# A change to a kernel

A Trainium2 kernel in raw Bass. Each change is traced through the code before it is run; then its result is given, and at the end why.

## The inputs

From the reference program:

~~~python
D_MODEL = 2048
BATCH = 1
SEQ = 256
DEPTH = 1
D_MIX = D_MODEL
D_RWKV = D_MIX // 2
RWKV_HEAD = 64
RWKV_HEADS = D_RWKV // RWKV_HEAD
D_POOL = D_MIX - D_RWKV
POOL_WINDOWS = (2, 4, 8, 16)
N_POOL_GROUPS = len(POOL_WINDOWS)
POOL_GROUP = D_POOL // N_POOL_GROUPS
DECAY_LORA = max(32, int(round(1.8 * D_RWKV ** 0.5 / 32)) * 32)
AAA_LORA = max(32, int(round(1.8 * D_RWKV ** 0.5 / 32)) * 32)
GATE_LORA = max(32, int(round(0.6 * D_RWKV ** 0.8 / 32)) * 32)
RWKV_SPLITS = (D_RWKV, 2 * D_RWKV, 3 * D_RWKV, 3 * D_RWKV + DECAY_LORA, 3 * D_RWKV + DECAY_LORA + AAA_LORA)
N_RWKV_COLS = 3 * D_RWKV + DECAY_LORA + AAA_LORA + GATE_LORA
D_IN = N_RWKV_COLS + D_POOL
D_FF = ((8 * D_MODEL // 3 + 255) // 256) * 256
CONV_WIDTH = 3
N_MOD = 6
RMS_EPS = 1e-6
GN_EPS = 64e-5
L2_EPS = 1e-12
ROPE_THETA = 500000.0
NORM_EPS = 1e-6
BLOCK = 128
MAX_POS_OFFSET = 1024
MLA_HEADS = D_MODEL // 128
MLA_NOPE = 128
MLA_ROPE = 64
MLA_V = 128
MLA_QK = MLA_NOPE + MLA_ROPE
def setup_inputs(seed=0):
    out = dict(first_inputs(seed))
    for name, value in second_inputs(seed + 1).items():
        if name != "x":
            out[name + "_2"] = value
    return out
def setup_inputs(seed=0):
    import zlib
    import numpy as np
    out = dict(_drawn_inputs(seed))
    spreads = {}
    factors = {'b_ada': 3.097,
     'w2': 2.704,
     'a0': 4.572,
     'ln_x_w': 4.393,
     'ln_x_b': 8.0,
     'pool_b': 8.0,
     'conv_b': 8.0,
     'g_pre_2': 4.044,
     'g_post_2': 5.399,
     'g_kv_2': 8.0}
    for name, (base, spread) in spreads.items():
        noise = np.random.default_rng([zlib.crc32(name.encode()), seed]).standard_normal(out[name].shape)
        drawn = base * np.exp(spread * noise) if base else spread * noise
        out[name] = jnp.asarray(drawn.astype(out[name].dtype))
    for name, factor in factors.items():
        out[name] = (out[name] * factor).astype(out[name].dtype)
    return out
~~~

## The kernel

This version passes the check below. Parts that the changes do not touch are left out, as marked.

~~~python
from contextlib import ExitStack
import concourse.bass as bass
from concourse import mybir
F32 = mybir.dt.float32
F32R = mybir.dt.float32r
I32 = mybir.dt.int32
ACT = mybir.ActivationFunctionType
ALU = mybir.AluOpType
AX = mybir.AxisListType
P = 128
T = 256
D = 2048
DT = D // P
# ... lines 14 to 24 left out
for _name, _n in (("c", 16), ("c_2", 16), ("b_ada", 144), ("norm1_g", 16), ("mu", 27), ("w0", 8), ("a0", 8),
# ... lines 26 to 30 left out
class Book:
    def __init__(self):
        self.n = {}
    def up(self, name, k=1):
        self.n[name] = self.n.get(name, 0) + k
        return self.n[name]
    def at(self, name):
        return self.n.get(name, 0)
SLOTS = 4
UNIT, SLOT_OF, SLOT_BEFORE, WIDE, LANDED = {}, [], [], [], []
def lay_units():
# ... lines 42 to 44 left out
    for i in range(12):
        up = [("up", i, k) for k in range(8)] if i < 11 else []
        down = [("down", i - 1, s) for s in range(4)] if i else []
        keys += up + down
# ... lines 49 to 52 left out
    for n, key in enumerate(keys):
# ... lines 54 to 58 left out
        SLOT_OF.append(slot)
        SLOT_BEFORE.append(last.get(slot))
        WIDE.append(4 * (416, 512, 384)[key[2]] if key[0] == "in" else {("kv", 4): 1024}.get(key, 2048))
        landed[slot] += 32 if key[-1] == "qr" else 16
        LANDED.append(landed[slot])
# ... lines 64 to 79 left out
MIXED_AT = {p + 3: i for p, i in SCORES_AT.items()}
def attention_units():
    keys = []
    for half in range(2):
        for i in range(4):
            keys += [("mla", half, i, w) for w in ("qr", "q0", "q1", "kvb", "z0", "z1")]
        keys += [("proj", half, k) for k in range(8)]
    for w in ("qr", "q0", "q1"):
        keys.remove(("mla", 1, 0, w))
        keys.insert(keys.index(("proj", 0, 0)), ("mla", 1, 0, w))
    for k in range(2):
        keys.insert(keys.index(("proj", 1, 0)), ("gl", k))
    return keys
ATTENTION = attention_units()
def down_bank(i, s):
# ... lines 95 to 112 stand in the diff
    return behind
QUARTERS = quarter_loads()
def last_z_bank(half, i):
    return 2 if (half, i) == (1, 3) else 0
FIRST_PART, N_UNITS = lay_units()
def program(nc, xT_in, consts, att_consts, params, pos, w_ada, w_in, w2, a2, g2, pool_w, w_out, w_up, w_down,
            w_ada2, w_in2, w_kvb, w_mla, w_dil, w_o, out):
    ctx = ExitStack()
    with ctx:
        ctx.enter_context(nc.sbuf_tensor("arena", [P, (229344 - 16512) // 4 - 8], F32))
        def at(name, kb, shape, dt=F32):
            return nc.alloc_sbuf_tensor_at(name, shape, dt, offset=BASE + int(kb * KB))
        def sem(name):
            return ctx.enter_context(nc.semaphore(name))
        def sems(name, n):
# ... lines 128 to 134 left out
        AD = [at(f"ada{k}", 16 + 8 * k, [P, 2048]) for k in range(4)]
# ... lines 136 to 138 left out
        mod = at("mod", 92.5, [P, 9 * DT])
# ... lines 140 to 146 left out
        AH, AL = ACTS[:, :, 0, :], ACTS[:, :, 1, :]
# ... lines 148 to 194 left out
        rsty = at("rsty", W0 + 86, [P, T])
        rstx = at("rstx", 94.75, [P, T])
        ssum = at("ssum", W0 + 89, [P, T])
        sqx = [at(f"sqx{b}", W0 + place, [P, 4, T]) for b, place in enumerate((88, 72))]
        sqy = [at(f"sqy{b}", W0 + place, [P, 4, T]) for b, place in enumerate((92, 76))]
        sumx = at("sumx", W0 + 84, [P, T])
        sumy = at("sumy", W0 + 85, [P, T])
        gain = at("gain", W0 + 110, [P, DT])
        hf = at("hf", W0 + 90, [P, DT, T])
        hf2 = at("hf2", W0 + 40, [P, DT, T])
        HH = [at(f"hid_high{b}", W0 + place, [P, 4, T], F32R) for b, place in enumerate((32, 88))]
        HL = [at(f"hid_low{b}", W0 + place, [P, 4, T], F32R) for b, place in enumerate((36, 92))]
        dacc = at("dacc", W0 + 40, [P, 2, D])
        rawu = [at(f"rawu{b}", W0 + 56 + 1.125 * b, [P, T + 2]) for b in range(4)]
        cva = [at(f"cva{b}", W0 + 61 + b, [P, T]) for b in range(4)]
# ... lines 210 to 216 stand in the diff
        acc_g = [at("acc_g0", W0 + 106, [P, 2, T])[:, :, :], at("acc_g1", W0 + 99, [P, 10, T])[:, 0:10:9, :]]
        CB = [at(f"c_wide{k}", W0 + place, [P, DT, 32]) for k, place in enumerate((107.75, 107))]
        ROW = [at(f"mod_row{k}", W0 + place, [P, 512]) for k, place in enumerate((109.75, 109))]
        acc2 = [at(f"acc2{b}", W0 + place, [P, 512]) for b, place in enumerate((106, 108, 104))]
        BH = at("mix_high", W0 + 32, [P, 8, T], F32R)
        BL = at("mix_low", W0 + 40, [P, 8, T], F32R)
        Y = at("Y", W0 + 48, [P, DT, T])
        CKH = at("ckv_high", W0 + 64, [P, 4, T], F32R)
        CKL = at("ckv_low", W0 + 68, [P, 4, T], F32R)
        sgl = [at(f"sgl{b}", W0 + place, [P, 2, T]) for b, place in enumerate((86, 88, 106))]
        sgz = [at(f"sgz{b}", W0 + place, [P, 2, T]) for b, place in enumerate((64, 66, 106))]
        vd = at("vd", W0 + 68, [P, 3, 2, 512])
        ktn = at("ktn", W0 + 72, [P, 2, T])
        vv = at("vv", W0 + 74, [P, 2, 2, P])
        qn = at("qn", W0 + 76, [P, 2, T])
# ... lines 232 to 256 left out
        bank = [ctx.enter_context(nc.psum_tensor(f"bank{b}", [P, 512], F32)) for b in range(8)]
# ... lines 258 to 261 left out
        def pr(name, k=0, n=1):
            return par[:, PAR[name][0] + k:PAR[name][0] + k + n]
# ... lines 264 to 274 left out
        f_free = sem("f_free")
# ... lines 276 to 288 left out
        ada_free = sem("ada_free")
# ... lines 290 to 302 left out
        gate_sp = sem("gate_sp")
        out_landed = sem("out_landed")
        h_ready = sem("h_ready")
        sq_done = sem("sq_done")
        sums_ready = sem("sums_ready")
        out_ready = sem("out_ready")
        oo_scaled = sem("oo_scaled")
        half_taken = sem("half_taken")
        norms_ready = sem("norms_ready")
        keys_ready = sem("keys_ready")
        bonus_go = sem("bonus_go")
        bonus_ready = sem("bonus_ready")
        gains_ready = sem("gains_ready")
        gates_ready = sem("gates_ready")
        y_ready = sem("y_ready")
# ... lines 318 to 325 stand in the diff
            return 0 if t >= 8 else 1
        def mod_col(t):
            return 4 * (t // 2) + DT * (t % 2) if t < 8 else 4 * t
        freed = {}
        K_BANK, NK = (0, 1, 2, 3, 4, 5, 7), 7
        uses, use_of = [], {}
        def use(*key):
            use_of[key] = len(uses)
            uses.append(key)
        for tt in range(2):
            for hb in range(2):
                use(tt, "M1", hb)
            for k in range(2):
                for hb in range(2):
                    use(tt, "M24", hb, k)
# ... lines 341 to 372 left out
        def _(sp):
# ... lines 374 to 385 left out
            def ada_rows(w, first, quarters=range(4)):
                for s in quarters:
                    if B.at("ada") >= 4:
                        sp.wait_ge(a_free, B.at("ada") - 3)
# ... lines 390 to 392 left out
                    B.up("ada")
            def ada_quarter(w, first, q):
                k = B.up("adf") - 1
                if k >= 2:
                    sp.wait_ge(f_free, k - 1)
# ... lines 398 to 400 left out
            def first_turns(n):
                for _ in range(n):
                    k = B.up("adf") - 1
                    if k >= 2:
                        sp.wait_ge(f_free, k - 1)
                    t, eighth = divmod(k, 8)
                    block, turn = FIRST_TURNS[t]
                    src = (w_ada, w_ada2)[block][256 * eighth:256 * eighth + 256, 512 * turn:512 * turn + 512]
                    sp.dma_start(AE[k % 2][:, :].rearrange("p (j n) -> p j n", j=2),
                                 src.rearrange("(j p) n -> p j n", p=P)).then_inc(f_landed[k % 2], 16)
# ... lines 411 to 424 left out
                    ada_rows(w_ada, P * mod_col(t), (1,))
                    in_rows(t // 2, 2)
                    ada_rows(w_ada, P * mod_col(t), (2, 3))
            sp.wait_ge(a_free, 32)
            for k in range(2):
                load(("rkv", k), cols_of(w_in, P * k))
            sp.wait_ge(gate_pe, 1)
            sp.dma_start(w2a2[0:64, :], w2).then_inc(extra_landed, 16)
            sp.dma_start(w2a2[64:P, :], a2).then_inc(extra_landed, 16)
            sp.dma_start(g2a[:, :], g2[0:P, :]).then_inc(extra_landed, 16)
            sp.dma_start(g2b[0:32, :], g2[P:160, :]).then_inc(extra_landed, 16)
            sp.dma_start(pwt[:, :, :, :], pool_w.rearrange("g (k p) n -> p g k n", p=P)).then_inc(pw_landed, 16)
            for k in range(2, 24):
                load(("rkv", k), cols_of(w_in, P * k))
                if k == 5:
# ... lines 440 to 448 stand in the diff
            sp.wait_ge(ada_full, AFTER + 1)
            sp.dma_start(xT[:, :, :], xT_in.rearrange("(j p) t -> p j t", p=P)).then_inc(x_back, 16)
            ada_rows(w_ada, 2 * D + 512 * (N_EARLY - 9), (0, 1))
            sp.wait_ge(gate_sp, 1)
            for k in range(2):
                load(("w_out", k), cols_of(w_out, P * k))
            ada_rows(w_ada, 2 * D + 512 * (N_EARLY - 9), (2, 3))
            sp.wait_ge(a_free, 4 * N_EARLY - 2)
            load(("w_out", 2), cols_of(w_out, 2 * P))
            sp.wait_ge(a_free, 4 * N_EARLY)
            load(("w_out", 3), cols_of(w_out, 3 * P))
            sp.wait_ge(gate_sp, 2)
            sp.dma_start(con[:, C_BLK:C_BLK + C_ATT], att_consts).then_inc(extra_landed, 16)
            for k in range(4, 16):
                load(("w_out", k), cols_of(w_out, P * k))
            def ups(i, ks):
                for k in ks:
                    load(("up", i, k), cols_of(w_up, i * 512 + 5632 * (k % 2) + P * (k // 2)))
            def downs(i, ss):
                for s in ss:
                    load(("down", i, s), w_down[i * 512:i * 512 + 512, 512 * s:512 * s + 512], kt=4, cols=512)
# ... lines 470 to 472 left out
            def behind(*key):
                for k in QUARTERS.get(key, ()):
                    quarter(k // 4, k % 4)
            ups(0, range(4))
# ... lines 477 to 479 left out
            for k in range(4, 8):
                ups(0, (k,))
                behind("up", 0, k)
            for i in range(1, 11):
                for k in range(8):
                    ups(i, (k,))
                    behind("up", i, k)
                for s in range(4):
                    downs(i - 1, (s,))
                    behind("down", i - 1, s)
            downs(10, range(4))
# ... lines 491 to 501 left out
            for key in ATTENTION + [("gl", k) for k in range(2, 16)]:
# ... lines 503 to 515 left out
                elif w == "qr":
# ... lines 517 to 524 left out
                elif w[0] == "q":
# ... lines 526 to 528 left out
                if half or i:
                    gate_rows({"kvb": 2, "q0": 1, "q1": 1, "z0": 2, "z1": 2}.get(w, 0))
            for key in DILATED:
# ... lines 532 to 535 left out
                elif key[0] == "dil":
# ... lines 537 to 539 left out
                elif key[0] == "glz":
# ... lines 541 to 553 left out
        def _(pool):
            for k, credit in enumerate(bank_free + list(x_free.values()) + [ada_free]):
                pool.memset(small[:, 40 + k:41 + k], 0.0).then_inc(credit, 1)
            B = Book()
            def after(ins):
                ins.then_inc(pool_seq, 1)
                pool.wait_ge(pool_seq, B.up("pool_seq"))
            def summed(o, src, n, first=0):
                for j in range(n):
# ... lines 563 to 565 left out
                    elif j:
# ... lines 567 to 574 left out
                w, win, n = 1, WINDOWS[k // 2], 0
                cur = src
                while w < win:
                    after(pool.tensor_tensor(pa[n % 2][:, 16:272], cur[:, 16:272], cur[:, 16 - w:272 - w], ALU.add))
                    cur = pa[n % 2]
                    w, n = 2 * w, n + 1
                after(pool.tensor_scalar(ztmp[:, :], cur[:, 16:272], 1.0 / win, None, ALU.mult))
                after(pool.tensor_tensor(ztmp[:, 0:16], cur[:, 16:32], cc(C_INVC + 16 * (k // 2), 16), ALU.mult))
                pool.tensor_tensor(zp[:, k, :], ztmp[:, :], src[:, 16:272], ALU.subtract).then_inc(zp_ready, 1)
                pool.wait_ge(zp_ready, k + 1)
            k = 0
            for t, (block, _) in enumerate(FIRST_TURNS):
                for eighth in range(8):
                    pool.wait_ge(f_landed[k % 2], 16 * (k // 2 + 1))
                    for j in range(2):
# ... lines 590 to 599 stand in the diff
                    ins.then_inc(f_free, 1)
                    pool.wait_ge(f_free, k)
                pool.memset(small[:, 56:57], 0.0).then_inc(ada_sums, 1)
            pool.wait_ge(bonus_go, 1)
            for h in range(2):
                js = slice(4 * h, 4 * h + 4)
                after(pool.tensor_tensor(rk[h][:, :, :], rkv[:, js, :], rkv[:, 8 + 4 * h:12 + 4 * h, :], ALU.mult))
                pool.tensor_tensor(rk[h][:, :, :], rk[h][:, :, :], pr("r_k", 4 * h, 4).unsqueeze(2).broadcast_to([P, 4, T]),
                                   ALU.mult).then_inc(bonus_ready, 1)
            for k in range(4):
                u = use_of["bonus", k]
                pool.wait_ge(k_free[u % NK], u // NK + 1)
            for h in range(2):
                js = slice(4 * h, 4 * h + 4)
                after(pool.tensor_tensor(bon[:, js, :], bon[:, js, :], pr("ln_b", 4 * h, 4).unsqueeze(2).broadcast_to([P, 4, T]),
                                         ALU.add))
                after(pool.tensor_tensor(bon[:, js, :], bon[:, js, :], gg[:, js, :], ALU.mult))
                pool.tensor_tensor(gg[:, js, :], gg[:, js, :], pr("ln_w", 4 * h, 4).unsqueeze(2).broadcast_to([P, 4, T]),
# ... lines 618 to 630 left out
            for turn in range(N_LATE):
                acc = acc_g[turn % 2]
                if turn >= 2:
                    pool.wait_ge(ada_full, N_EARLY + 1 + N_FFN + turn - 1)
# ... lines 635 to 651 left out
        def _(pe):
# ... lines 653 to 659 left out
            def ada(*accs, n=4):
                pe.wait_ge(ada_sums, B.up("ada_sums", len(accs)))
                pe.wait_ge(ada_free, B.up("ada_free"))
                for k, acc in enumerate(accs):
                    for m in range(n):
                        part = acc[:, m * P:m * P + P] if len(acc.shape) == 2 else acc[:, m // 2, m % 2 * P:m % 2 * P + P]
                        mm = pe.matmul(bank[6][:, n * k + m:n * k + m + 1], part, cc(C_ONES, 1), start=True, stop=True)
                mm.then_inc(ada_full, 1)
            def mod_piece():
# ... lines 669 to 676 left out
                if q == 0:
                    pe.wait_ge(ada_free, B.up("ada_free"))
# ... lines 679 to 774 left out
            def in_units(q, c):
# ... lines 776 to 786 left out
                for b, m, col, cols in (((0, 0, 0, P), (0, 1, P, P), (1, 0, 288, P), (1, 1, 256, 32)),
                                        ((2, 0, 0, P), (2, 1, P, P), (3, 0, 2 * P, P), (3, 1, 3 * P, P)),
                                        ((5, 0, 0, P), (5, 1, P, P), (7, 0, 2 * P, P)))[c]:
                    ns = slice(col, col + cols)
# ... lines 791 to 850 left out
            for k in range(24):
                if k == 1:
                    second_stage()
                elif k == 8:
# ... lines 855 to 857 left out
                elif k == 10:
                    pe.wait_ge(zp_ready, 8)
                    pooled((3,))
                elif k == 18:
# ... lines 862 to 864 left out
                elif k == 20:
# ... lines 866 to 891 left out
            for tt in range(2):
# ... lines 893 to 971 left out
                for c in range(2):
# ... lines 973 to 996 left out
                          True, False)
                    mod_piece()
                    for hb in range(2):
                        in_sbuf(tt, "Z", c, hb)
                        o = k_bank(tt, "U", c, hb)
                        for j in range(RT):
                            mm = pe.matmul(o[rows, CH * j:CH * j + CH], XT[rows, hb, j, :], Z[rows, hb, j, :],
                                           start=True, stop=True)
                        k_done(mm)
                    mod_piece()
                    for hb in range(2):
                        in_sbuf(tt, "U", c, hb)
                    k_done(pairs(os, lambda j, hb: TOK["B"][rows, j, half[hb]], lambda j, hb: U[rows, hb, j, :],
                                 False, True))
                    k_done(pairs(oy, lambda j, hb: U[rows, hb, j, :], lambda j, hb: M24[rows, hb, j, 1, :],
# ... lines 1012 to 1018 stand in the diff
            block_sums("mean", lambda k: rkv[:, 16 + 2 * k:18 + 2 * k, :])
            for p in range(2):
                mod_piece()
            o = k_bank("var")
            for k in range(4):
                pe.wait_ge(act_to_pe, B.up("act_to_pe"))
                mm = token_sums(o, tmp1, (2 * k, 2 * k + 1))
            k_done(mm)
            mod_piece()
            pe.wait_ge(norms_ready, B.up("norms_ready"))
            for k in range(4):
                k_done(spread(k_bank("varb", k), k))
            for p in range(5):
                mod_piece()
            pe.wait_ge(high_done, UNIT["w_out", 0] + 1)
# ... lines 1034 to 1036 left out
            for n, j in enumerate((8, 9, 10, 11, 12, 13, 14, 15, 0, 1, 2, 3, 4, 5, 6, 7)):
                if n == 0:
                    pe.wait_ge(y_ready, 1)
                elif n >= 8 and j % 2 == 0:
# ... lines 1041 to 1059 left out
            def down(i, s):
                n = UNIT["down", i, s]
# ... lines 1062 to 1064 left out
                freed["down", s] = B.at(f"x_free{b}") + 1
# ... lines 1066 to 1068 left out
                if i == 9:
                    freed["sums", s] = freed["down", s]
# ... lines 1071 to 1097 left out
            for i in range(12):
                if i == 0:
                    tiled([("up", 0, k) for k in range(3)], 0)
                    std(("up", 0, 3), 3)
                elif i < 11:
                    for k in range(4):
                        paired(("up", i, k), k)
                if i < 11:
                    for k in range(4, 8):
                        paired(("up", i, k), k % 4)
                if i == 11:
                    for s in range(3):
                        sums_turned(s)
                if i:
                    for s in range(4):
# ... lines 1113 to 1119 stand in the diff
                pe.matmul(o[:, 0:T], cc(C_ONES), sqy[0][:, j, :], start=j == 0, stop=False, skip_group_check=True)
            ox = x_bank(7)
            for j in range(4):
                pe.matmul(ox[:, 0:T], cc(C_ONES), sqx[0][:, j, :], start=j == 0, stop=False, skip_group_check=True)
            pe.wait_ge(sums_ready, 3)
            x_done(tile_sums(o[:, 0:T], sumy, sqy[1], 4, 28, False))
            pe.wait_ge(act_to_pe, B.up("act_to_pe"))
            x_done(tile_sums(ox[:, 0:T], sumx, sqx[1], 4, None, False))
            tiled([("kv", k) for k in range(3)], DT)
            std(("kv", 3), 3)
            begin(UNIT["kv", 4], 0)
            wh, wl = w_parts(UNIT["kv", 4], 16, 64)
            for j in range(16):
                mm = three(bank[0][0:64, 0:T], wh[:, j], wl[:, j], AH[:, j, :], AL[:, j, :], j == 0, j == 15)
            mm.then_inc(unit_done, 1)
# ... lines 1135 to 1161 left out
            for half in range(2):
                for i in range(4):
                    if 4 * half + i != 4:
                        opening(half, i, i > 0)
                    if 4 * half + i in (3, 4, 6):
                        ada(acc_g[(3, 4, 6).index(4 * half + i) % 2])
# ... lines 1168 to 1211 left out
                for k in range(8):
                    proj8(("proj", half, k), k % 4, 4 * half + 4)
                    if half and k == 2:
                        ada(acc_g[1])
            for k in range(2, 16):
                paired(("gl", k), k % 4)
            for p, key in enumerate(DILATED):
                if key[0] == "dv":
                    values(key, 2 * (key[2] % 2))
                elif key[0] == "dil":
                    paired(key, key[2] % 4)
                elif key[0] == "glz":
# ... lines 1224 to 1264 left out
        def _(act):
# ... lines 1266 to 1282 left out
            def mod_piece(k=1):
                for _ in range(k):
# ... lines 1285 to 1288 left out
                    elif q == 4:
                        act.wait_ge(ada_full, t + 1 + (t >= AFTER))
                        col = mod_col(t)
                        act.activation(mod[:, col:col + 4], bank[6][:, 0:4], ACT.Copy).then_inc(ada_free, 1)
# ... lines 1293 to 1303 left out
            def h_high(shift, hf):
                for j in range(DT):
                    from_dve()
                    act.activation(AH[:, j, :], hf[:, j, :], ACT.Identity, bias=mod[:, shift + j:shift + j + 1])\
# ... lines 1308 to 1346 left out
            def second_stage():
                n = 0
                for j in range(RT):
                    xw()
                    b = XB[n % 3]
                    act.activation(sg[:, j, :], bank[b][:, 0:T], ACT.Sigmoid, bias=pr("w0", j))
                    act.activation(aa[:, j, :], bank[b][:, T:2 * T], ACT.Sigmoid, bias=pr("a0", j)).then_inc(x_free[b], 1)
# ... lines 1354 to 1360 left out
            for k in range(24):
# ... lines 1362 to 1369 left out
                elif k == 18:
                    xw()
                    act.activation(hn[:, :, :], bank[5][:, 0:2 * DT], ACT.Sqrt).then_inc(x_free[5], 1)
                elif k == 21:
# ... lines 1374 to 1425 left out
            for k in range(4):
# ... lines 1427 to 1431 left out
                elif k == 2:
# ... lines 1433 to 1449 left out
            for i in range(12):
                for k in range(8):
                    if i < 11:
                        ahead(UNIT["up", i, k] + 2)
                    else:
                        ahead(UNIT["down", 9, k] + 2)
# ... lines 1456 to 1460 left out
                        act.activation(rawu[k % 2][:, 2:T + 2], bank[k % 4][:, 0:T], ACT.Copy)\
                            .then_inc(bank_free[k % 4] if i == 0 and k < 4 else half_taken, 1)
                    if k % 2 == 0 and (k or i):
                        finish(i)
                    if k == 7 and 0 < i < 10:
                        for s in range(4):
                            ahead(UNIT["down", i - 1, s] + 2)
                    if k == 1 and i == 11:
                        break
            for s in range(4):
                ahead(UNIT["down", 9, s] + 2)
            act.activation(gain[:, :], pr("norm_f", 0, DT), ACT.Square).then_inc(act_seq, 1)
            act.wait_ge(act_seq, B.up("act_seq"))
            act.activation(gain[:, :], gain[:, :], ACT.Sqrt, bias=eps[:, 0:1]).then_inc(act_seq, 1)
            act.wait_ge(act_seq, B.up("act_seq"))
# ... lines 1476 to 1482 stand in the diff
                    act.activation(cosM[:, :], tang[:, 0, :], ACT.Sin)
                    act.activation(cosD[:, :], tang[:, 1, :], ACT.Sin).then_inc(act_to_dve, 1)
                    sqrt_table()
                if s > 1:
                    ahead(UNIT["kv", s - 2])
                    act.wait_ge(sums_ready, s)
                x, y = sqx[s % 2], sqy[s % 2]
                for m in range(2):
                    if m == 0:
                        act.wait_ge(bank_free[s], freed[UNIT["down", 10, s]])
                    else:
                        act.wait_ge(x_free[down_bank(10, s)], freed["down", s])
                    for j in (2 * m, 2 * m + 1):
                        if s < 3:
                            act.activation(x[:, j, :], xT[:, 4 * s + j, :], ACT.Square)
# ... lines 1498 to 1510 left out
            for h in range(2):
                act.activation(kpe[64 * h:64 * h + 64, :], bank[0][0:64, 0:T], ACT.Copy)
                act.activation(rsw[64 * h:64 * h + 32, :], bank[0][32:64, 0:T], ACT.Copy)
                ins = act.activation(rsw[64 * h + 32:64 * h + 64, :], bank[0][0:32, 0:T], ACT.Copy)
            ins.then_inc(bank_free[0], 1)
# ... lines 1516 to 1520 left out
            def taken_qr(half, i):
                unit("mla", half, i, "qr")
                act.activation(qr[:, :], bank[1][:, 0:T], ACT.Copy)
                for r in range(0, P, 64):
                    act.activation(rsw[r:r + 32, :], bank[1][r + 32:r + 64, 0:T], ACT.Copy)
                    ins = act.activation(rsw[r + 32:r + 64, :], bank[1][r:r + 32, 0:T], ACT.Copy)
                ins.then_inc(bank_free[1], 1)
# ... lines 1528 to 1603 left out
            for p, key in enumerate(DILATED):
# ... lines 1605 to 1627 left out
                elif key[0] == "dil":
# ... lines 1629 to 1637 left out
                elif key[0] == "glz":
# ... lines 1639 to 1645 left out
                elif key[1] >= 6:
# ... lines 1647 to 1660 left out
        def _(v):
            B = Book()
            f32 = lambda t: t.bitcast(F32)
            def seq(ins):
                ins.then_inc(dve_seq, 1)
# ... lines 1666 to 1692 left out
            def with_bias(turns, col, n):
                v.wait_ge(ada_free, turns + 1)
                seq(v.tensor_tensor(mod[:, col:col + n], mod[:, col:col + n], pr("b_ada", col, n), ALU.add))
            def ada_take(col, n=4):
                v.wait_ge(ada_full, N_EARLY + 1 + B.up("ada_full"))
                v.tensor_tensor(mod[:, bass.ds(col, n)], bank[6][:, 0:n], par[:, bass.ds(col + PAR["b_ada"][0], n)],
                                ALU.add).then_inc(ada_free, 1)
            def wide(name, n, k=0):
                return pr(name, k, n).unsqueeze(2).broadcast_to([P, n, T])
# ... lines 1702 to 1704 left out
            def modulated(p):
# ... lines 1706 to 1708 left out
                seq(v.scalar_tensor_tensor(gs[:, 4 * p:4 * p + 4], mod[:, DT + 4 * p:DT + 4 * p + 4], 1.0,
                                           pr("norm1_g", 4 * p, 4), ALU.add, ALU.mult))
                for j in js:
                    v.tensor_scalar(hf[:, j, :], hf[:, j, :], gs[:, j:j + 1], mod[:, j:j + 1], ALU.mult, ALU.add)\
                        .then_inc(dve_to_act, 1)
                for j in js:
                    from_act()
                    ins = v.tensor_tensor(AL[:, j, :], hf[:, j, :], f32(AH[:, j, :]), ALU.subtract)
                return ins
            def h_tiles(shift, hf, third, rstd=rstd):
                for j in range(DT + 2):
# ... lines 1720 to 1724 left out
                    if j >= 2:
                        from_act()
                        k = j - 2
                        v.scalar_tensor_tensor(AL[:, k, :], hf[:, k, :], mod[:, shift + k:shift + k + 1], f32(AH[:, k, :]),
# ... lines 1729 to 1767 left out
            seq(v.scalar_tensor_tensor(tw[0:64, :], d[0:64], pr("mu", 24)[0:64], cur[0:64], ALU.mult, ALU.add))
            seq(v.scalar_tensor_tensor(ta[64:P, :], d[64:P], pr("mu", 24)[64:P], cur[64:P], ALU.mult, ALU.add))
            cur, d = shifted(1)
            seq(v.scalar_tensor_tensor(tg[:, :], d, pr("mu", 25), cur, ALU.mult, ALU.add))
            cur, d = shifted(2, 32)
            seq(v.scalar_tensor_tensor(tg2[0:32, :], d, pr("mu", 26)[0:32], cur, ALU.mult, ALU.add))
# ... lines 1774 to 1785 left out
            def pooled(groups):
                for g in groups:
                    xw()
                    b = XB[g % 3]
                    for m in range(2):
                        k = 2 * g + m
                        ins = v.tensor_scalar(yp[:, k, :], bank[b][:, m * T:m * T + T], pr("pool_b", k), pr("pool_s", k),
                                              ALU.add, ALU.mult)
                    ins.then_inc(x_free[b], 1)
                    B.up(f"x_free{b}")
            def scaled(k, b):
                xw()
                ins = v.tensor_tensor(kk[:, 2 * k:2 * k + 2, :], kk[:, 2 * k:2 * k + 2, :],
                                      bank[b][:, :].rearrange("p (a b) -> p a b", a=2), ALU.mult)
                if b == 6:
                    seq(ins)
                else:
                    ins.then_inc(x_free[b], 1)
# ... lines 1804 to 1821 left out
            for k in range(24):
# ... lines 1823 to 1826 left out
                v.scalar_tensor_tensor(rkv[:, k, :], dsh[:, :], pr("mu", k), cur, ALU.mult, ALU.add)\
# ... lines 1828 to 1831 left out
                elif k == 4:
                    chunk_sums(0, 4)
                elif k == 6:
                    chunk_sums(4, 4)
                elif k == 8:
                    pooled((0, 1, 2))
                elif k == 10:
                    pooled((3,))
                if 8 <= k < 16:
                    j = k - 8
                    seq(v.tensor_scalar(kk[:, j, :], rkv[:, k, :], pr("k_k", j), None, ALU.mult))
                    seq(v.scalar_tensor_tensor(ktmp[:, :], aa[:, j, :], -1.0, rkv[:, k, :], ALU.add, ALU.mult))
                    seq(v.scalar_tensor_tensor(rkv[:, k, :], ktmp[:, :], pr("k_a", j), rkv[:, k, :], ALU.mult, ALU.add))
                    if j == 7:
                        v.memset(small[:, 61:62], 0.0).then_inc(keys_ready, 1)
                elif k == 16:
# ... lines 1848 to 1851 left out
                elif k == 18:
# ... lines 1853 to 1857 left out
                elif k == 20:
# ... lines 1859 to 1861 left out
                elif k == 21:
                    a_and_b()
                elif k == 23:
# ... lines 1865 to 1885 left out
            for tt in range(2):
# ... lines 1887 to 1919 left out
                for c in range(2):
                    rows = slice(CH * c, CH * c + CH)
                    n = 2 * tt + c
                    for hb in range(2):
                        o, f = k_get(tt, "Z", c, hb)
                        v.tensor_tensor(Z[rows, hb, :, :], heads(o[rows, :]), Z[rows, hb, :, :], ALU.add).then_inc(f, 1)
                    o, f = k_get(tt, "S", c)
                    v.tensor_tensor(stmp[:, :, :], heads(o[:, :]), S[n % 2][:, :, :], ALU.add).then_inc(f, 1)
                    act_moved(tt, "S", c)
                    v.tensor_tensor(S[(n + 1) % 2][:, :, :], stmp[:, :, :],
                                    pc[:, :, n].unsqueeze(2).broadcast_to([P, RT, CH]), ALU.mult).then_inc(dve_to_pe, 1)
                    v.wait_ge(dve_to_pe, 7 + n + 1)
                    act_moved(tt, "YS", c)
                    o, f = k_get(tt, "Y", c)
                    y = rkv[:, 16:24, CH * n:CH * n + CH]
# ... lines 1935 to 1942 stand in the diff
            for k in range(4):
                o, f = k_get("mean", k)
                v.scalar_tensor_tensor(kkn[:, 2 * k:2 * k + 2, :], o[:, :].rearrange("p (a b) -> p a b", a=2),
                                       -1.0 / 64, vT[:, 2 * k:2 * k + 2, :], ALU.mult, ALU.add).then_inc(f, 1)
            for k in range(4):
                act_moved("mean", k)
            from_act()
            v.tensor_tensor(AL[:, 8:16, :], yp[:, :, :], f32(AH[:, 8:16, :]), ALU.subtract).then_inc(y_ready, 1)
            ahead("w_out", 0, to=0)
            act_moved("var")
            v.reciprocal(hn[:, :, :], hn[:, :, :]).then_inc(norms_ready, 1)
            v.wait_ge(gains_ready, 2)
            def y_low(k):
                from_act()
                js = slice(2 * k, 2 * k + 2)
# ... lines 1958 to 1973 left out
            with_bias(N_EARLY + 1, 2 * DT, 3 * DT)
            seq(v.scalar_tensor_tensor(gs[:, :], mod[:, 4 * DT:5 * DT], 1.0, pr("norm2_g", 0, DT), ALU.add, ALU.mult))
# ... lines 1976 to 1991 left out
            for k in range(16):
                if k in (2, 8):
                    seq(v.tensor_scalar(ang[:, k // 8, :], posf[:, :], pr("freq", k // 8 * 2), None, ALU.mult))
                    angle(k // 8, tang[:, k // 8, :], 0.25, 1.5707964)
                elif k in (5, 11):
                    angle(k // 8, ang[:, k // 8, :], 0.0, 0.0)
                unit("w_out", k)
                seq(v.scalar_tensor_tensor(xT[:, k, :], bank[k % 4][:, 0:T], mod[:, 2 * DT + k:2 * DT + k + 1],
                                           xT[:, k, :], ALU.mult, ALU.add))
                v.scalar_tensor_tensor(xT[:, k, :], bank[k % 4][:, T:2 * T], mod[:, 2 * DT + k:2 * DT + k + 1],
# ... lines 2002 to 2013 left out
            def conv(i, n):
# ... lines 2015 to 2022 left out
                seq(v.tensor_scalar(o, u[:, 2:T + 2], pr("conv", 3 * k + 2), pr("conv_b", k), ALU.mult, ALU.add))
                seq(v.scalar_tensor_tensor(o, u[:, 1:T + 1], pr("conv", 3 * k + 1), o, ALU.mult, ALU.add))
                v.scalar_tensor_tensor(o, u[:, 0:T], pr("conv", 3 * k), o, ALU.mult, ALU.add).then_inc(raw_free, 1)
# ... lines 2026 to 2029 left out
            def low_hidden(i, k):
                from_act()
                ins = v.tensor_tensor(HL[i % 2][:, k, :], hfu[:, :], f32(HH[i % 2][:, k, :]), ALU.subtract)
                if k < 3:
                    seq(ins)
                else:
                    ins.then_inc(dve_to_pe, 1)
                    v.wait_ge(dve_to_pe, B.up("dve_to_pe"))
            def evicted(r, s, m, ins):
                if m == 0:
                    ins.then_inc(bank_free[s], 1)
                    B.up(f"bank_free{s}")
                else:
                    ins.then_inc(x_free[down_bank(r, s)], 1)
                    B.up(f"x_free{down_bank(r, s)}")
            def turn_half():
                h = B.up("turn_half") - 1
                turn, (q, m) = h // 8, divmod(h % 8, 2)
                k = 8 * N_FIRST + h // 2
                if m == 0:
                    v.wait_ge(f_landed[k % 2], 16 * (k // 2 + 1))
                acc = acc2[turn % 3][:, :]
                for j in (2 * m, 2 * m + 1):
                    col = cact[:, (0 if turn < 4 else DT) + 4 * q + j:(0 if turn < 4 else DT) + 4 * q + j + 1]
                    w = AF[k % 2][:, 512 * j:512 * j + 512]
                    if q == j == 0:
                        seq(v.tensor_scalar(acc, w, col, None, ALU.mult))
                    elif j < 3:
                        seq(v.scalar_tensor_tensor(acc, w, col, acc, ALU.mult, ALU.add))
                    else:
                        v.scalar_tensor_tensor(acc, w, col, acc, ALU.mult, ALU.add).then_inc(f_free, 1)
                        v.wait_ge(f_free, k + 1)
                if h % 8 == 7:
                    v.memset(small[:, 56:57], 0.0).then_inc(ada_sums, 1)
            def down_sums(r):
                for s in range(4):
                    ahead("down", r, s)
                    unit("down", r, s)
                    for m, o in ((0, bank[s]), (1, bank[down_bank(r, s)])):
                        d = dacc[:, m, 512 * s:512 * s + 512]
                        u = o[:, :]
                        if r:
# ... lines 2072 to 2078 stand in the diff
                for n in range(8):
                    if i < 11:
                        ahead("up", i, n)
                    else:
                        ahead("down", 9, n)
                    if n % 2 and (n > 1 or i):
                        low_hidden(i - (n == 1), (n // 2 - 1) % 4)
                    if i < 11:
                        conv(i, n)
                    if n % 2 == 0 and (n or i):
                        gated((n // 2 - 1) % 4)
                    if n == 1 and i == 11:
                        v.memset(small[:, 61:62], 0.0).then_inc(dve_to_act, 1)
                    if i < 11 and n in halves_behind(i)[0]:
                        turn_half()
                    if n == 7 and 0 < i < 10:
# ... lines 2095 to 2097 left out
            def add_turned(s):
                v.wait_ge(turned_sums, s + 1)
                for k in range(4 * s, 4 * s + 4):
                    m = k % 4 // 2
                    o = bank[TURN_BANK[s]] if m else bank[s]
                    ins = v.scalar_tensor_tensor(xT[:, k, :], o[:, k % 2 * T:k % 2 * T + T],
                                                 mod[:, 5 * DT + k:5 * DT + k + 1], xT[:, k, :], ALU.mult, ALU.add)
                    if k % 2:
                        b = f"x_free{TURN_BANK[s]}" if m else f"bank_free{s}"
                        ins.then_inc(x_free[TURN_BANK[s]] if m else bank_free[s], 1)
# ... lines 2108 to 2110 left out
            v.wait_ge(ada_free, N_EARLY + 1 + 10 + 1)
# ... lines 2112 to 2114 left out
            ahead("down", 10, 2, to=0)
            add_turned(2)
            for s in range(4):
                if s == 1:
                    add_turned(3)
                    ahead("down", 10, 3, to=0)
                elif s == 3:
                    ahead("kv", 0, to=0)
                tiles = range(4 * s, 4 * s + 4)
                v.wait_ge(bank_free[s], turned_in[s][0])
                v.wait_ge(x_free[TURN_BANK[s]], turned_in[s][1])
                unit("down", 10, s)
                for k in tiles:
                    o = bank[s] if k % 4 < 2 else bank[down_bank(10, s)]
                    ins = v.scalar_tensor_tensor(xT[:, k, :], o[:, k % 2 * T:k % 2 * T + T], mod[:, 5 * DT + k:5 * DT + k + 1],
# ... lines 2130 to 2136 stand in the diff
            for b in XB:
                v.wait_ge(x_free[b], B.at(f"x_free{b}") + 1)
            v.wait_ge(ada_free, N_EARLY + 1 + N_FFN + 1)
            seq(v.scalar_tensor_tensor(gs[:, :], mod[:, 7 * DT:8 * DT], 1.0, pr("g_pre", 0, DT), ALU.add, ALU.mult))
            seq(v.tensor_tensor(gs[:, :], gs[:, :], pr("norm_f", 0, DT), ALU.mult))
            moved(4)
            seq(v.reciprocal(rsty[:, :], rsty[:, :]))
            from_act()
            h_tiles(6 * DT, hf, ("kv", 2), rsty)
            ahead("kv", 3, to=0)
            moved(7)
            seq(v.reciprocal(rstx[:, :], rstx[:, :]))
            for k in range(4):
                ahead("kv", k)
                raw_tile(k)
# ... lines 2152 to 2157 left out
            seq(v.tensor_scalar(sinM[:, :], sinM[:, :], pr("freq", 1), None, ALU.mult))
            seq(v.tensor_scalar(sinD[:, :], sinD[:, :], pr("freq", 3), None, ALU.mult))
# ... lines 2160 to 2195 left out
            for half in range(2):
                for i in range(4):
                    if 4 * half + i != 4:
                        opening(half, i, i > 0)
                    if 4 * half + i in (3, 4, 6):
                        ada_take(8 * DT + 4 * (3, 4, 6).index(4 * half + i))
# ... lines 2202 to 2243 left out
                for k in range(8):
                    if half == 0:
                        for j in (2 * k, 2 * k + 1):
                            seq(v.scalar_tensor_tensor(xT[:, j, :], xT[:, j, :], pr("norm_f", j), rstx[:, :], ALU.mult,
# ... lines 2248 to 2251 left out
                    if half == 0:
                        ins = v.tensor_copy(o, bank[k % 4][:, :])
                    else:
                        ins = v.tensor_tensor(o, bank[k % 4][:, :], o, ALU.add)
                    ins.then_inc(bank_free[k % 4], 1)
                    B.up(f"bank_free{k % 4}")
                    if half and k == 2:
                        ada_take(8 * DT + 12)
# ... lines 2260 to 2275 left out
            for p, key in enumerate(DILATED):
# ... lines 2277 to 2309 left out
                elif key[0] == "dil":
                    n = key[2]
                    if n < 6:
# ... lines 2313 to 2316 left out
                        ins = rotate(dst[0:32, n // 2, :], cosD[0:32, :], sinD[0:32, :], rsw[0:32, :])
                        if n == 5:
                            ins.then_inc(dve_to_pe, 1)
                        else:
                            seq(ins)
# ... lines 2322 to 2326 left out
                elif key[0] == "glz":
                    added(sgz[key[1] // 2 % 3][:, key[1] % 2, :], key[1] % 2)
                elif key[0] == "dproj":
# ... lines 2330 to 2342 left out
            v.wait_ge(ada_free, N_EARLY + 1 + N_FFN + N_LATE + 1)
            v.tensor_tensor(gs[:, :], mod[:, 8 * DT:9 * DT], pr("g_post", 0, DT), ALU.mult).then_inc(dve_to_act, 1)
# ... lines 2345 to 2355 left out
def constants():
    import numpy as np
    i = np.arange(P)
    row, col = i[:, None], i[None, :]
    same = row // CH == col // CH
    con = np.zeros((P, C_WKV), np.float32)
    con[:, C_ONES:C_ONES + P] = 1
    con[:, C_ID:C_ID + P] = row == col
    con[:, C_BLK:C_BLK + P] = same
    con[:, C_MU:C_MU + P] = same & (row < col)
    con[:, C_MU + P:C_MU + 2 * P] = same & (row <= col)
    for k, n in enumerate(LEVELS):
        low = (row // (2 * n) == col // (2 * n)) & (row // n % 2 == 1) & (col // n % 2 == 0)
# ... lines 2369 to 2373 left out
    causal = col <= row
    for m, dilation in enumerate((1, 1, 4, 16)):
        near = (row - col) % dilation == 0
        before = near & ((col >= row) if m == 1 else True)
# ... lines 2378 to 2391 left out
def kernel(**inputs):
# ... lines 2393 to 2402 left out
    par = dict(
        c=columns(inputs["c"]), c_2=columns(inputs["c_2"]),
        b_ada=np.concatenate([columns(inputs["b_ada"]), columns(inputs["b_ada_2"])], 1),
# ... lines 2406 to 2427 left out
~~~

## The check

Each version is built for the chip and then run in the instruction-level simulator with its race detector on. The run must end, and the outputs must be finite and agree with the reference within bounds. A version can fail by a data race, a semaphore race, a deadlock, NaN or inf, wrong values, a read of memory that it has not written, or a refusal by the build. The simulator fills memory that was never written with NaN and refuses most reads of bytes that still belong to an earlier tile. The race detector takes semaphore waits and drains, with what follows from them, as order. Queue order serves between TensorE's matmuls and transposes, except in the row-tile case below; on another engine it does not order a compute instruction's write after an earlier compute instruction's read, whatever the distance. It also counts as data races, when nothing orders them, two engines on one PSUM bank and 32-partition quadrant, reads included; two matmuls from different row tiles of one tiling mode into one bank and quadrant; and two Pool instructions in which different Q7 cores both read or both write the same 16 partitions, the cores being counted from each operand's start partition. A wait on an engine's compute instruction covers its earlier compute instructions. Most reads of SBUF or PSUM bytes last written under another tensor's name are refused, padding included.

## Change 1, to the kernel above

~~~diff
--- before.py
+++ after.py
@@ -95,18 +95,18 @@
     return (4, 5, 7)[(4 * i + s) % 3] if i < 10 else (5, 4, 7, 5)[s]
 TURN_BANK = (5, 7, 4, 7)
 def halves_behind(i):
-    ups = {0: (2, 4, 6, 7), 1: (1, 3, 5, 7), 10: (1, 3, 5, 7)}.get(i, (1, 3, 5, 6, 7))
-    return ups, (0, 1, 2, 3) if 0 < i < 10 else ()
+    ups = {0: (2, 4, 5, 6, 7), 1: (1, 3, 5, 7), 10: (1, 3, 5, 6, 7)}.get(i, (1, 2, 3, 5, 6, 7) if i < 5 else (1, 3, 5, 6, 7))
+    return ups, (0, 1, 2, 3) if 0 < i < 10 else (0, 1, 2) if i == 11 else ()
 def quarter_loads():
     order, halves = [], []
     for i in range(12):
-        ups, downs = halves_behind(i) if i < 11 else ((), ())
+        ups, downs = halves_behind(i)
         for n in range(8 if i < 11 else 0):
             order.append(("up", i, n))
             halves += [len(order) - 1] * (n in ups)
-        for s in range(4 if i else 0):
-            order.append(("down", i - 1, s))
-            halves += [len(order) - 1] * (s in downs)
+        if i:
+            order += [("down", i - 1, s) for s in range(4)]
+        halves += [len(order) - 4 + s for s in (downs if i < 10 else halves_behind(11)[1] if i == 10 else ())]
     behind = {}
     for k in range(2, len(halves) // 2):
         behind.setdefault(order[halves[2 * k - 3] + 4], []).append(k)
@@ -210,7 +210,7 @@
         sil = at("sil", W0 + 66, [P, T])
         hfu = at("hfu", W0 + 67, [P, T])
         AE = [at(f"ade{k}", 4 * k, [P, 1024]) for k in range(2)]
-        acc_e = [at(f"acc_e{k}", 8 + 2 * k, [P, 512]) for k in range(2)]
+        acc_e = at("acc_e", 8, [P, 512])
         prod_e = at("prod_e", 12, [P, 512])
         AG = [at(f"adg{k}", W0 + 100 + 2 * k, [P, 512]) for k in range(2)]
         prod_g = at("prod_g", W0 + 104, [P, 512])
@@ -318,8 +318,8 @@
         turned_sums = sem("turned_sums")
         block = ctx.enter_context(nc.Block())
         XB = (4, 5, 7)
-        N_EARLY, N_FIRST, N_FFN, N_LATE = 8 + 11, 2, 11, 4
-        FIRST_TURNS = ((1, 7), (0, 16 + 3))
+        N_EARLY, N_FIRST, N_TURNS, N_FFN, N_LATE = 8 + 11, 1, 12, 11, 4
+        FIRST_TURNS = ((0, 16 + 3),)
         AFTER = 8 + 4
         IN_COLS = (3072, 3488, 4000, 4384)
         def home(t):
@@ -440,9 +440,8 @@
                     sp.wait_ge(gate_pe, 2)
                     sp.wait_ge(zp_ready, 8)
                     first_turns(2)
-                elif k in (8, 9, 11, 12, 14, 15, 17, 18, 20, 21, 23):
+                elif k in (8, 9, 11, 12, 14, 15):
                     first_turns(1)
-            first_turns(3)
             sp.wait_ge(unit_done, FIRST_PART)
             for t in range(N_EARLY - 9):
                 ada_rows(w_ada, 2 * D + 512 * t)
@@ -590,10 +589,10 @@
                         w = AE[k % 2][:, 512 * j:512 * j + 512]
                         col = cact[:, DT * block + 2 * eighth + j:DT * block + 2 * eighth + j + 1]
                         if eighth == j == 0:
-                            ins = pool.tensor_scalar(acc_e[t][:, :], w, col, None, ALU.mult)
+                            ins = pool.tensor_scalar(acc_e[:, :], w, col, None, ALU.mult)
                         else:
                             after(pool.tensor_scalar(prod_e[:, :], w, col, None, ALU.mult))
-                            ins = pool.tensor_tensor(acc_e[t][:, :], prod_e[:, :], acc_e[t][:, :], ALU.add)
+                            ins = pool.tensor_tensor(acc_e[:, :], prod_e[:, :], acc_e[:, :], ALU.add)
                         if j == 0:
                             after(ins)
                     k += 1
@@ -1012,7 +1011,7 @@
                                  False, True))
                     mod_piece()
                     if n == 0:
-                        ada(*acc_e)
+                        ada(acc_e)
             for k in ("S", "Y"):
                 in_sbuf(1, k, 1)
             pe.wait_ge(dve_to_pe, B.up("dve_to_pe", 4))
@@ -1113,7 +1112,7 @@
                         if i == 11 and s == 1:
                             sums_turned(3)
                         down(i - 1, s)
-                    ada(acc2[(i - 1) % 3])
+                    ada(*[acc2[t % 3] for t in ((i - 1,) if i < 11 else (10, 11))])
             o = x_bank(4)
             for j in range(4):
                 pe.wait_ge(sq_done, 24 + j + 1)
@@ -1476,7 +1475,7 @@
             ahead(UNIT["down", 10, 3])
             for s in range(4):
                 if s == 1:
-                    act.wait_ge(f_free, 8 * N_FIRST + 4 * N_FFN)
+                    act.wait_ge(f_free, 8 * N_FIRST + 4 * N_TURNS)
                     from_dve()
                     act.activation(sinM[:, :], ang[:, 0, :], ACT.Sin)
                     act.activation(sinD[:, :], ang[:, 1, :], ACT.Sin)
@@ -1935,8 +1934,7 @@
                     v.tensor_tensor(y, heads(o[:, :]), y, ALU.add).then_inc(f, 1)
                     if n == 0:
                         v.wait_ge(ada_full, AFTER + 1)
-                        v.tensor_copy(mod[:, 76:80], bank[6][:, 4:8])
-                        v.tensor_tensor(mod[:, 124:128], bank[6][:, 0:4], pr("b_ada", 124, 4), ALU.add).then_inc(ada_free, 1)
+                        v.tensor_copy(mod[:, 76:80], bank[6][:, 0:4]).then_inc(ada_free, 1)
             act_moved(1, "U", 1, 0)
             act_moved(1, "U", 1, 1)
             v.memset(small[:, 62:63], 0.0).then_inc(gate_sp, 1)
@@ -2072,7 +2070,7 @@
                             evicted(r, s, m, v.tensor_tensor(d, u, d, ALU.add))
                         else:
                             evicted(r, s, m, v.tensor_copy(d, u))
-                    if s in halves_behind(r + 1)[1]:
+                    if s in halves_behind(r + 1 if r < 9 else 11)[1]:
                         turn_half()
                 ada_take(5 * DT + 4 * r)
             for i in range(12):
@@ -2130,7 +2128,7 @@
                                                  xT[:, k, :], ALU.mult, ALU.add)
                     if k % 2:
                         evicted(10, s, k % 4 // 2, ins)
-            ada_take(5 * DT + 40)
+            ada_take(5 * DT + 40, 8)
             ahead("kv", 1, to=0)
             for s in range(4):
                 taken(s)
~~~

### Trace

1. Hunks in order.
 - `halves_behind` adds halves to groups 0, 2 to 4 and 10, plus (0, 1, 2) as the downs of 11.
 - `quarter_loads` places the downs of 11 at the `("down", 9, s)` keys.
 - `acc_e` becomes one [P, 512] tile at 8 KB.
 - `N_FIRST` 2→1; `N_TURNS` = 12 is new; `FIRST_TURNS` loses (1, 7).
 - SP issues fewer `first_turns`.
 - Pool and PE use the single `acc_e`.
 - PE's last FFN `ada` takes `acc2[1]` and `acc2[2]`.
 - ACT's `f_free` bound uses `N_TURNS`.
 - DVE takes bank 6 columns 0:4 only after chunk 0.
 - `down_sums(9)` runs halves.
 - The last `ada_take` takes 8 columns.

2. Number of halves. Group 0 has 5. Group 1 has 4+4 = 8. Groups 2 to 4 have 6+4 each, so 30. Groups 5 to 9 have 5+4 each, so 45. Group 10 has 5 ups and no downs, and group 11 has 3. The sum is 96 = 12·8, matching 12 turns and 48 quarters. The ups tuple returned for 11 is unused: `range(8 if i < 11 else 0)` and `if i < 11 and n in ...` both exclude it.

3. Do SP and DVE agree on positions? In `quarter_loads`, i = 10 appends four `("down", 9, s)` keys and takes (0, 1, 2); i = 11 takes none. In `down_sums`, r = 9 uses `halves_behind(11)[1]`, also (0, 1, 2), and r < 9 uses r + 1 as before. They agree.

4. Does any quarter fall off the end of `order`? It has 8 + 10·12 + 4 = 132 keys. The last quarter, 47, uses `halves[91]`, which is up(10, 6) at 116+6 = 122; +4 gives 126 = down(9, 2). SP calls `behind("down", i - 1, s)` up to i = 10, so this key is issued. Quarter 46 uses `halves[89]` = up(10, 3), 119+4 = 123 = up(10, 7), also issued. Quarter 2 uses `halves[1]` = 4, +4 = 8 = up(1, 0), issued.

5. Can the denser use deadlock? Quarter 2 is now first read by half 4 at up(0, 7), position 7, while its load stands behind position 8. DVE's half comes after `conv(0, 7)`, so PE work through position 7 is behind it; SP needs only loads through position 8 and `f_free` for quarter 0, finished at position 4. In general, the load stands at `halves[2k-3]+4` and the reader at `halves[2k]`, at least three positions past `halves[2k-3]`; the load is at most one position beyond the reader. With four slots this needs only units already retired. At the end, quarter 47 stands behind 126 and is first read at half 94, down(9, 1), 125: still one ahead. The slot waits themselves are left out, but no printed line forms a cycle.

6. `f_free` and `f_landed`. SP issues 2 first loads at k = 5 and one at each of 8, 9, 11, 12, 14, 15: 8 in all, equal to Pool's 8 eighths. DVE starts at `8 * N_FIRST` = 8 and waits `f_landed[0]` ≥ 80, after four earlier loads worth 64. SP's load 8 waits `f_free` ≥ 7. The last quarter has k = 55 and leaves `f_free` = 56; ACT waits 8 + 4·12 = 56. That bound is reachable because DVE does half 95 in `down_sums(9)`, before its final down tiles.

7. Is `acc2` overwritten before PE reads it? Turn t+3 reuses turn t's tile, and DVE waits on `ada_full` for turn t in `ada_take` at the end of `down_sums(t)`. Halves done by then must not exceed 8t+24. For t = 0 to 8 the counts are 13, 23, 33, 43, 52, 61, 70, 79, 88, against 24, 32, 40, 48, 56, 64, 72, 80, 88. The last is exactly equal: half 88, the start of turn 11 in `acc2[2]`, comes in group 10, after `ada_take` of turn 8. The wait closes it with no margin left.

8. Does PE get its sums? At group i it waits for 1 + i: one Pool inc and i turns. Halves done through `down_sums(i-1)` cover 8i at every i (13 ≥ 8, 52 ≥ 40, 93 or more ≥ 80). At i = 11, `B.up("ada_sums", 2)` gives 1 + 10 + 2 = 13, met after half 95. DVE's own wait for turn 9 needs only PE's `ada` at i = 10, earlier in PE's queue. No cycle appears.

9. Counts of `ada_full` and `ada_free`. The two-tile `ada` makes one `ada_full` inc and takes one credit, so `N_FFN` = 11 still holds. The bound before `gs` is 19+1+11+1 = 32: 1 credit, 19 early, 1 first, 11 FFN. At chunk 0 the single `tensor_copy` now carries the `ada_free` inc that the removed addition carried.

10. Values. Turn 19 of block one is now alone, in bank columns 0:4, and goes to `mod[:, 76:80]`; its bias comes from `with_bias(N_EARLY + 1, 2 * DT, 3 * DT)`, columns 32 to 80. Block two's turn 7 becomes FFN turn 11. `ada` puts turn 10 in columns 0:4 and turn 11 in 4:8; `ada_take(120, 8)` writes 120:128 with matching `b_ada`. The first reader shown of 112:128, the `g_pre` line, waits for 32. The weight address in `quarter` is left out; its use by turn number extends naturally.

11. Memory. `acc2[2]` at W0+104 to 106 is live later than before, and `hf` covers W0+90 to 106. Does `hf` overwrite it early? The printed `h_tiles(6 * DT, hf, ...)` comes after `ada_take`'s `ada_full` wait, hence after PE's reads. ACT's first squares use W0+88 to 96. `AF`'s place is left out; ACT's `f_free` wait of 56 covers its later trigonometric writes. `prod_g` shares 104 but belongs to the late turns in attention.

12. The removed `first_turns(3)` took away SP waits on `f_free`. The following loads still wait for `unit_done` and `a_free`, and `xT` over the `AE` and `acc_e` bytes still waits for `ada_full` at `AFTER + 1`, after PE has read `acc_e`. `acc_e` keeps a two-dimensional shape, so `ada` takes its first branch.

13. No fault was found. The riskiest access is turn 11's first write into `acc2[2]`, closed by `v.wait_ge(ada_full, ...)` in turn 8's `ada_take`; next is quarter 47's load, closed by the position arithmetic. The forecast is a pass, with doubt left by the omitted slot waits and addresses.

Verdict before the run: it passes the check (chance of passing: 80 in 100).

### Result

The version passed the check. It also gave the right result on a Trainium2 chip.

## Why change 1 passed

A near version deadlocked:

~~~text
DeadlockException: Deadlock detected!
simulate(): machine quiescent with 22 timeline(s) still parked — deadlock:
  core 0 I-1619: parked on SemWait { wait: SyncWait { sync_type: semaphore, id: 163, ant_name: Some("sq_done"), wait_mode: sem_ge_imm, wait_value: Some(1), wait_reg: None }, receive_overhead_ns: 8 }
  core 0 I-19757: parked on SemWait { wait: SyncWait { sync_type: semaphore, id: 151, ant_name: Some("k_full"), wait_mode: sem_ge_imm, wait_value: Some(60), wait_reg: None }, receive_overhead_ns: 8 }
[cut]
~~~

From that version to this one:

~~~diff
--- before.py
+++ after.py
@@ -211,5 +211,5 @@
         hfu = at("hfu", W0 + 67, [P, T])
         AE = [at(f"ade{k}", 4 * k, [P, 1024]) for k in range(2)]
-        acc_e = [at(f"acc_e{k}", 8 + 2 * k, [P, 512]) for k in range(2)]
+        acc_e = at("acc_e", 8, [P, 512])
         prod_e = at("prod_e", 12, [P, 512])
         AG = [at(f"adg{k}", W0 + 100 + 2 * k, [P, 512]) for k in range(2)]
@@ -590,8 +590,8 @@
                         col = cact[:, DT * block + 2 * eighth + j:DT * block + 2 * eighth + j + 1]
                         if eighth == j == 0:
-                            ins = pool.tensor_scalar(acc_e[t][:, :], w, col, None, ALU.mult)
+                            ins = pool.tensor_scalar(acc_e[:, :], w, col, None, ALU.mult)
                         else:
                             after(pool.tensor_scalar(prod_e[:, :], w, col, None, ALU.mult))
-                            ins = pool.tensor_tensor(acc_e[t][:, :], prod_e[:, :], acc_e[t][:, :], ALU.add)
+                            ins = pool.tensor_tensor(acc_e[:, :], prod_e[:, :], acc_e[:, :], ALU.add)
                         if j == 0:
                             after(ins)
@@ -1012,5 +1012,5 @@
                     mod_piece()
                     if n == 0:
-                        ada(*acc_e)
+                        ada(acc_e)
             for k in ("S", "Y"):
                 in_sbuf(1, k, 1)
~~~

The easiest break is the `ada_sums` count after chunk 0. `FIRST_TURNS` now has one entry, so Pool's `pool.memset(small[:, 56:57], 0.0).then_inc(ada_sums, 1)` runs once. PE's helper waits `B.up("ada_sums", len(accs))`. `ada(acc_e)` with one bare tile makes that 1, which Pool meets. The rule comes from the code: the running total of tiles passed to `ada` must not exceed the increments that can be made by then.

The near version kept a list of two tiles and `ada(*acc_e)`, so PE waited for 2. The only other printed increments come from DVE's `turn_half`, after the chunk loop; any from Pool's late turns, in lines left out, serve the attention part, later still. In chunk 0 DVE stands at `v.wait_ge(ada_full, AFTER + 1)`, 13, whose increment follows PE's blocked wait. The message prints two other waits, without naming their engines (`sq_done` 1, `k_full` 60) and is cut before any `ada_sums` wait; those are likely knock-on, and the pair is not named.

At the other end, `ada(*[acc2[t % 3] ...(10, 11)])` raises the target to 1 + 10 + 2 = 13, which Pool's one and DVE's 12 turns meet. The 96 halves give exactly 12 turns and 48 quarters, and half 88, which reuses `acc2[2]`, comes just after `ada_take` of turn 8.

The trace in hindsight. The forecast was right. Step 8 decided it: "one Pool inc and i turns" is the count the near version broke, and 13 at the end recounts. It did not spell out the wait at chunk 0, where `len(accs)` is 1; step 12 noted only the tile's shape, and step 13 named `acc2[2]` as riskiest instead. The recounts of 96 halves, 132 keys, quarters 46 and 47, `f_free` 56 and `ada_free` 32 agree. Steps 5, 10, 11 and 12 leaned partly on left-out lines: slot waits, the `quarter` address, `AF`'s place and `xT`'s place. The pass settles those doubts for the checker, and the chip run gave the right result.

To carry over. When a change cuts the number of partial sums that one engine signals, recount the waiter's target where it is built from a list's length, at the first use and the last, and check whether any later increment sits behind the same wait.
